# A change to a kernel

A Trainium2 kernel in raw Bass. Each change is traced through the code before it is run; then its result is given, and at the end why.

## The inputs

From the reference program:

~~~python
D_MODEL = 1024
BATCH = 1
SEQ = 256
DEPTH = 2
GRID_W = 64
MEM_LEN = 256
HEAD_DIM = 64
Q_BLOCK = 128
ROPE_THETA = 10000.0
LN_EPS = 1e-5
RMS_EPS = 1e-6
NA_HEADS = 4
NA_ROWS = 8
NA_COLS = 16
GQA_HEADS = 8
GQA_KV_HEADS = 2
GQA_GROUP = GQA_HEADS // GQA_KV_HEADS
MLA_HEADS = 4
MLA_Q_RANK = 256
MLA_KV_RANK = 128
MLA_NOPE = 64
MLA_ROPE = 32
MLA_V = 64
N_BRANCH = 3
A_WIDTH = NA_HEADS * HEAD_DIM
B_WIDTH = GQA_HEADS * HEAD_DIM
C_WIDTH = MLA_HEADS * MLA_V
IN_SPLITS = (A_WIDTH, A_WIDTH, A_WIDTH,
             B_WIDTH, GQA_KV_HEADS * HEAD_DIM, GQA_KV_HEADS * HEAD_DIM,
             MLA_Q_RANK, MLA_KV_RANK, MLA_ROPE,
             N_BRANCH * D_MODEL)
IN_COLS = sum(IN_SPLITS)
MEM_HEADS = 4
MEM_HEAD_DIM = D_MODEL // MEM_HEADS
D_FF = ((8 * D_MODEL // 3 + 127) // 128) * 128
N_EXPERTS = 8
TOP_K = 2
N_DENSE = (DEPTH + 1) // 2
N_MOE = DEPTH // 2
ALPHA = (2 * DEPTH) ** 0.25
BETA = (8 * DEPTH) ** -0.25
ATT_HEADS = D_MODEL // HEAD_DIM
MAX_REACH = 2048
def setup_inputs(seed=0):
    out = dict(first_inputs(seed))
    for name, value in second_inputs(seed + 1).items():
        if name != "x":
            out[name + "_2"] = value
    return out
def setup_inputs(seed=0):
    import zlib
    import numpy as np
    out = dict(_drawn_inputs(seed))
    spreads = {}
    factors = {'na_rpb': 2.83,
     'gqa_q_norm': 8.0,
     'gqa_k_norm': 8.0,
     'mla_q_norm': 4.377,
     'mla_kv_norm': 3.814,
     'ssm_a_re_2': 200.0,
     'ssm_glu_b_2': 8.0,
     'ssm_a_im_2': 30.76,
     'ssm_log_dt_2': 34.648,
     'ssm_b_re_2': 42.792,
     'ssm_b_im_2': 42.856,
     'ssm_c_re_2': 43.44,
     'ssm_c_im_2': 42.568}
    for name, (base, spread) in spreads.items():
        noise = np.random.default_rng([zlib.crc32(name.encode()), seed]).standard_normal(out[name].shape)
        drawn = base * np.exp(spread * noise) if base else spread * noise
        out[name] = jnp.asarray(drawn.astype(out[name].dtype))
    for name, factor in factors.items():
        out[name] = (out[name] * factor).astype(out[name].dtype)
    return out
~~~

## The kernel

This version passes the check below. Parts that the changes do not touch are left out, as marked.

~~~python
import itertools
from contextlib import ExitStack, contextmanager
import numpy as np
import concourse.bass as bass
from concourse import mybir
ALU = mybir.AluOpType
ACT = mybir.ActivationFunctionType
F32 = mybir.dt.float32
U32 = mybir.dt.uint32
AX = mybir.AxisListType
P = 128
T = 256
NT = T // P
D = 1024
KD = D // P
# ... lines 16 to 26 left out
D_FF = ((8 * D // 3 + 127) // 128) * 128
KF = D_FF // P
N_EXPERTS = 8
# ... lines 30 to 33 left out
Z_WIDTHS = [512, 512, 416, 512] + [512] * 6
# ... lines 35 to 43 left out
EVEN_IN, EVEN_OUT = 5120, 1536
# ... lines 45 to 52 left out
SLOT = 4096
NSLOT = 5
HID_CHUNKS = D_FF // 256
# ... lines 56 to 83 left out
class Line:
    def __init__(self, eng, sems):
        self.eng, self.sems = eng, sems
# ... lines 87 to 91 left out
    def at(self, name, count):
        return self.sems(name), self.value(name, count)
    def next(self, name, k=1):
        self.seen[name] = self.seen.get(name, 0) + k
        return self.at(name, self.seen[name])
    def passed(self, name, k=1):
        self.seen[name] = self.seen.get(name, 0) + k
    @contextmanager
    def loop(self, n, per):
        before = dict(self.seen)
# ... lines 102 to 114 left out
        self.next, self.uses = 0, [0] * n
        self.order = list(range(n))
    def emptied(self, b):
        return f"{self.name}{b}_emptied"
def program(nc, d, out, stop=None):
    ctx = ExitStack()
    with ctx:
# ... lines 122 to 124 left out
        def sems(name):
            if name not in sem_table:
                sem_table[name] = ctx.enter_context(nc.semaphore(name))
            return sem_table[name]
        weights = sb("weights", [P, NSLOT, SLOT])
        h = sb("h", [P, NT, D])
        hT = sb("hT", [P, KD, T])
        big_flat = sb("big", [P, NT * EVEN_IN])
        att = sb("att", [P, 6144])
        prob = sb("prob", [P, 2, NT, T])
        probT = sb("probT", [P, 2, NT, T])
# ... lines 136 to 151 left out
        gate = sb("gate", [P, NT, N_EXPERTS + 1])
# ... lines 153 to 165 left out
        headT = att[:, 0:4096]
        yT = att[:, 4096:6144].rearrange("p (k t) -> p k t", t=T)
        zn = big_flat[:, 0:NT * ZN].rearrange("p (t n) -> p t n", t=NT)
        gT = big_flat[:, NT * ZN:NT * ZN + 6144].rearrange("p (k t) -> p k t", t=T)
        m_prob = [buf.rearrange("p (h t n) -> p h t n", h=2, t=NT)
                  for buf in (prob[:, :, :, :].rearrange("p b t n -> p (b t n)"),
                              big_flat[:, NT * ZN + 6144:NT * ZN + 7168])]
        m_probT = probT[:, :, :, :].rearrange("p b t n -> p (b t n)").rearrange("p (h j n) -> p h j n", h=2, j=NT)
        cT = probT[:, :, :, :].rearrange("p b t n -> p (b t n)")[:, 0:768].rearrange("p (k t) -> p k t", t=T)
        rope_tmp = probT[:, :, :, :].rearrange("p b t n -> p (b t n)")[:, 768:1024]
        k_doubled = big_flat[:, NT * ZN + 6144:NT * ZN + 6656].rearrange("p (t n) -> p t n", t=NT)
        pe_doubled = big_flat[:, NT * ZN + 6656:NT * ZN + 6912].rearrange("p (t n) -> p t n", t=NT)
        bias_pair = bias[:, :, :, :]
        wide = big_flat[:, :].rearrange("p (t n) -> p t n", t=NT)
        ident = const[:, C_ID:C_ID + P]
# ... lines 181 to 186 stand in the diff
        few_T = att[:, 2048:2048 + KD * SLOTS].rearrange("p (k s) -> p k s", s=SLOTS)
        pick = att[:, 5120:5120 + NT * SLOTS].rearrange("p (t s) -> p t s", t=NT)
        hT_flat = hT[:, :, :].rearrange("p k t -> p (k t)")
        put_T = hT_flat[:, 0:PASSES * T].rearrange("p (q t) -> p q t", t=T)
        pick_gated = hT_flat[:, PASSES * T:PASSES * T + NT * SLOTS].rearrange("p (t s) -> p t s", t=NT)
        few_silu = head_gain[:, :].rearrange("p (b n) -> p b n", n=256)
        few_y = [buf.rearrange("p b t n -> p (b t n)") for buf in (prob, probT, bias)]
        hv = headT.rearrange("p (n t) -> p n t", t=T)
        mergedA = att[:, 0:2048].rearrange("p (t n) -> p t n", t=NT)
        ssm_b = att[:, 2048:3072].rearrange("p (c j n) -> p c j n", c=2, j=4)
        ssm_c = att[:, 3072:4096].rearrange("p (c j n) -> p c j n", c=2, j=SSM_TILES)
        rot_in = att[:, 0:1024].rearrange("p (c i t) -> p c i t", c=2, i=2)
        tmpA = att[:, 1024:1536].rearrange("p (i t) -> p i t", i=2)
        tmpB = att[:, 1536:2048].rearrange("p (i t) -> p i t", i=2)
        scanned = att[:, 4096:5120].rearrange("p (c i t) -> p c i t", c=2, i=2)
# ... lines 202 to 215 left out
        e_attT = att[:, 2048:4096].rearrange("p (k t) -> p k t", t=T)
        e_yT = att[:, 4096:5120].rearrange("p (k t) -> p k t", t=T)
        e_sig = att[:, 5120:6144].rearrange("p (k t) -> p k t", t=T)
        window = att[:, 4096:6144].rearrange("p (g s t) -> p g s t", g=4, s=NT)
        odd_T = big_flat[:, 4096:8192].rearrange("p (k t) -> p k t", t=T)
        y_out = big_flat[:, 0:2048].rearrange("p (t n) -> p t n", t=NT)
        ssm_v = [ssm_s[:, i, :] for i in range(16)]
        def e_queries(t):
            return (0, P) if t == 0 else (P, P + T)
        def table(col, n):
            return const[:, col:col + NT * n].rearrange("p (t n) -> p t n", t=NT)
        pair_mem = [ctx.enter_context(nc.psum_tensor(f"pair{i}", [P, NT, 512], F32)) for i in range(2)]
        bank_mem = [ctx.enter_context(nc.psum_tensor(f"bank{i}", [P, 512], F32)) for i in range(4)]
        pairs = Banks("pair", 2, pair_mem)
        banks = Banks("bank", 4, bank_mem)
# ... lines 231 to 236 stand in the diff
            return STAGES.index(stage) < n_stages
        PER_EXPERT = {"banks_filled": HID_CHUNKS * 2 + 2, "pair0_emptied": 7, "pair1_emptied": 6,
                      "bank0_emptied": 3, "bank1_emptied": 3, "bank2_emptied": 3, "bank3_emptied": 2,
                      "silu_done": HID_CHUNKS}
        for s in range(NSLOT):
            PER_EXPERT[f"slot{s}_landed"] = 16 * 4
            PER_EXPERT[f"slot{s}_used"] = 4
        EACH = {"banks_filled": N_EXPERTS * PER_EXPERT["banks_filled"]}
        EACH.update({k: N_EXPERTS * v for k, v in PER_EXPERT.items() if k.endswith("_emptied")})
        IN_FEW = {"banks_filled": N_GROUPS * (3 * HID_CHUNKS + HID_CHUNKS + 1 + 4 + 8 + 1 + 4),
# ... lines 247 to 251 left out
        def _(pe):
            L = Line(pe, sems)
            filled = [0]
            slot_owed = [None]
            filling = [None]
            def mm(o, lhsT, rhs, **flags):
                ins = pe.matmul(o, lhsT, rhs, **flags)
                if slot_owed[0] is not None:
                    ins.then_inc(sems(slot_owed[0]), 1)
                    slot_owed[0] = None
                return ins
            def mm_t(o, src, identity):
                return mm(o, src, identity, is_transpose=True, start=True, stop=True)
            def begin(ring, name, late=False, b=None):
                if b is None:
                    b = ring.order[ring.next % len(ring.order)]
                    ring.next += 1
                if ring.uses[b]:
                    pe.wait_ge(*L.at(ring.emptied(b), ring.uses[b]))
                ring.uses[b] += 1
                if not late:
                    filled[0] += 1
                jobs[name] = (ring, b, filled[0], ring.uses[b])
                return ring.views[b]
            def end_late(ins, name):
                ring, b, _, use = jobs[name]
                filled[0] += 1
                jobs[name] = (ring, b, filled[0], use)
                end(ins)
            def end(ins):
                ins.then_inc(sems("banks_filled"), 1)
            def emptied(name):
                ring, b, _, use = jobs[name]
                return L.at(ring.emptied(b), use)
# ... lines 286 to 301 left out
            def next_tile():
                n = tiles_used[0]
                tiles_used[0] += 1
                s = n % NSLOT
                pe.wait_ge(*L.at(f"slot{s}_landed", 16 * (n // NSLOT + 1)))
                return s
            def product(name, lhsT, k_tiles, widths, group):
                tiles = weight_tiles(k_tiles, widths, group)
                outs = []
                for c, k0, nk, w, _ in tiles:
                    s = next_tile()
                    n_out = -(-w // 512)
                    if k0 == 0:
                        outs = [begin(pairs, (name, c * n_out + i)) for i in range(n_out)]
# ... lines 316 to 326 left out
                    else:
                        ins.then_inc(sems(f"slot{s}_used"), 1)
            def entry(name, tname, src, widths, ready):
                ahead, tiles = [], []
                for t in range(NT):
                    pe.wait_ge(*L.next(ready))
# ... lines 333 to 355 left out
            def product_rows(name, lhsT, ready=None):
                tiles = []
                for t in range(NT):
                    o = begin(pairs, (name, t), late=True)
                    for c in range(2):
# ... lines 361 to 364 left out
                        for k in range(KD):
                            if ready and (t, c) == (0, 0) and k % 2 == 0:
                                pe.wait_ge(*L.next(ready))
# ... lines 368 to 399 left out
            def partial_product(outs, lhsT, nk, start, name=None):
                s = next_tile()
                for t in range(NT):
                    for k in range(nk):
                        ins = mm(outs[t], lhsT(k, t), weights[:, s, 512 * k:512 * k + 512],
                                 start=(start and k == 0), stop=(name is not None and k == nk - 1),
                                 skip_group_check=True)
                        if name is None and (t, k) == (NT - 1, nk - 1):
                            ins.then_inc(sems(f"slot{s}_used"), 1)
# ... lines 409 to 415 left out
            def hT_at(k, t):
                return hT[:, k, t * P:(t + 1) * P]
            def yT_at(k, t):
                return yT[:, k, t * P:(t + 1) * P]
            def heads(name, specs, filler=iter(()), steps=2, before=lambda i: None, behind=lambda i: None):
                n = len(specs)
                for i in range(n + 2):
# ... lines 423 to 443 left out
                    if i >= 2:
                        m = i - 2
                        qk, v, width, natural = specs[m]
                        pe.wait_ge(*emptied((name, "probT", m)))
# ... lines 448 to 499 left out
            def projected(l, branch, first, nk, ready):
                s = next_tile()
                pe.wait_ge(*emptied((("m", l), "value", ready)))
# ... lines 503 to 524 left out
            def mixer(l):
# ... lines 526 to 592 left out
                for i in range(PAIRS + 2):
# ... lines 594 to 622 left out
                    if i >= 2:
                        branch, m = branches[i - 2]
                        pe.wait_ge(*emptied((name, "probT", i - 2)))
# ... lines 626 to 646 left out
            def cross(l):
# ... lines 648 to 659 left out
                pe.wait_ge(*emptied((("hT", "mem", l), KD - 2)))
# ... lines 661 to 675 left out
            def down_product(name):
                outs = [begin(pairs, (name, "down", i)) for i in range(2)]
                k0 = 0
                for g, nk in enumerate(DOWN_GROUPS):
                    s = next_tile()
                    for i in range(2):
                        for t in range(NT):
                            for k in range(nk):
                                at = k * 1024 + 512 * i
                                ins = mm(outs[i][:, t, :], hidT[:, k0 + k, t * P:(t + 1) * P],
                                                weights[:, s, at:at + 512],
                                                start=(k0 + k == 0), stop=(k0 + k == KF - 1))
                        if g == len(DOWN_GROUPS) - 1 and i == 0:
                            end(ins)
                    ins.then_inc(sems(f"slot{s}_used"), 1)
                    k0 += nk
# ... lines 692 to 697 stand in the diff
                    rows_T(tname, t, h_at)
                    for c in range(2):
                        if t == 0:
                            tiles.append(next_tile())
                            outs.append(begin(pairs, (name, "up", c), late=True))
                        s = tiles[c]
                        for i in range(2):
                            for part in range(2):
                                for k in range(KD):
                                    if (c, i, part) == (0, 0, 0) and k % 4 == 0:
                                        pe.wait_ge(*emptied((tname, t, k // 4)))
                                    at = k * 512 + part * 256 + i * P
                                    ins = mm(outs[c][:, i, part * T + t * P:part * T + (t + 1) * P],
                                             weights[:, s, at:at + P], hT_at(k, t), start=(k == 0), stop=(k == KD - 1))
                        if t == 1:
# ... lines 713 to 737 stand in the diff
                                ins = mm(outs[t][:, i, :], hidT[:, k0 + k, t * P:(t + 1) * P],
                                         weights[:, s, at:at + 512], start=(k0 + k == 0), stop=False)
                    ins.then_inc(sems(f"slot{s}_used"), 1)
                    k0 += nk
                last, tiles = DOWN_GROUPS[together:], []
                for t in range(NT):
                    for i in range(2):
                        jobs[name, "down", t, i] = jobs[name, "down", t]
                        k1 = k0
                        for g, nk in enumerate(last):
# ... lines 748 to 753 stand in the diff
                                         weights[:, s, at:at + 512], start=False, stop=(k1 + k == KF - 1))
                            k1 += nk
                            if (t, i) == (1, 1) and g < len(last) - 1:
                                ins.then_inc(sems(f"slot{s}_used"), 1)
                        end_late(ins, (name, "down", t, i))
                slot_owed[0] = f"slot{s}_used"
            def ffn_body(name):
                for c in range(HID_CHUNKS + 1):
                    if c < HID_CHUNKS:
                        s = next_tile()
                        o = begin(pairs, (name, "up", c))
                        for t in range(NT):
                            for k in range(KD):
                                ins = mm(o[:, t, :], hT_at(k, t), weights[:, s, k * 512:(k + 1) * 512],
                                                start=(k == 0), stop=(k == KD - 1))
                        end(ins)
                        slot_owed[0] = f"slot{s}_used"
                    if c:
                        pe.wait_ge(*emptied((name, "up", c - 1)))
                        o = begin(banks, (name, "hidT", c - 1))
                        for i in range(2):
                            for t in range(NT):
                                at = (i * NT + t) * P
                                ins = mm_t(o[:, at:at + P], hid[:, (c - 1) % 2, t, i * P:(i + 1) * P], ident)
                        end(ins)
                pe.wait_ge(*emptied((name, "hidT", HID_CHUNKS - 1)))
                pe.wait_ge(*emptied((name, "hidT", HID_CHUNKS - 2)))
                down_product(name)
# ... lines 782 to 810 left out
            def few_tile(row, s):
                pe.wait_ge(*L.at(f"slot{s}_landed", 16 * (rounds[s] + few_count(row, s))))
            rounds = {}
            def few_group(g):
# ... lines 815 to 822 left out
                for c in range(HID_CHUNKS):
                    shared, owns = few_slots(first_row + c)
                    few_tile(first_row + c, shared)
                    for q, own in enumerate(owns):
# ... lines 827 to 829 left out
                        for k, j, ins in quads(o, lambda k: few_T[:, k, q * P:(q + 1) * P], KD, shared, own, 0, 512,
                                               first=SHARED if final else 0):
                            if final and (k, j) == (KD - 1, SHARED):
                                ins.then_inc(sems(f"slot{shared}_used"), 1)
                            if not final and (k, j) == (KD - 1, SHARED - 1):
                                ins.then_inc(sems(f"slot{own}_used"), 1)
# ... lines 836 to 842 left out
                outs = [[whole[q][:, i, :] for i in range(2)] for q in range(2)]
                outs.append([begin(banks, names[2][i], late=True)[:, :] for i in range(2)])
                k0 = 0
                for n, nk in enumerate(FEW_DOWN):
                    last = n == len(FEW_DOWN) - 1
                    if last:
                        for i in range(2):
                            pe.wait_ge(*emptied(("few_hidT", g, HID_CHUNKS - 1, i)))
# ... lines 851 to 853 left out
                    for q, own in enumerate(owns):
                        few_tile(row, own)
                        for i in range(2):
                            def part(k):
                                at = (k0 + k) * SLOTS + q * P
                                return few_hidT[:, at:at + P]
                            final = q == PASSES - 1
                            for k, j, ins in quads(outs[q][i], part, nk, shared, own, 512 * i, 1024, (n == 0, last),
                                                   first=SHARED if final else 0):
                                if (i, k) == (1, nk - 1) and j == (SHARED if final else SHARED - 1):
                                    ins.then_inc(sems(f"slot{shared if final else own}_used"), 1)
# ... lines 865 to 903 left out
            def moe():
# ... lines 905 to 919 left out
                with pe.If(largest < FEW + 1):
# ... lines 921 to 930 left out
                    pe.sem_inc(sems("banks_filled"), to_come("banks_filled", IN_FEW["banks_filled"]))
                    for s in range(2):
                        more = ALL_ROUNDS - few_count(FEW_ROWS - 2 + s, s)
                        pe.sem_inc(sems(f"slot{s}_landed"), 16 * more)
                        pe.sem_inc(sems(f"slot{s}_used"), more)
# ... lines 936 to 938 left out
                with pe.Else():
                    for s in range(NSLOT):
                        pe.wait_ge(*L.at(f"slot{s}_landed", 16 * (rounds[s] + 1)))
                        pe.sem_inc(sems(f"slot{s}_used"), 1)
# ... lines 943 to 945 left out
                    for i in range(2):
                        ring, b, _, _ = jobs[("ffn", 1), "down", i]
                        pe.wait_ge(*L.at(ring.emptied(b), ring.uses[b]))
                    pe.wait_ge(*L.at(f"slot{(tiles_used[0] - 1) % NSLOT}_used", tiles_used_at(0)))
                    for s in range(NSLOT):
                        pe.sem_inc(sems(f"slot{s}_landed"), 16 * (ALL_ROUNDS - EACH_ROUNDS))
                        pe.sem_inc(sems(f"slot{s}_used"), ALL_ROUNDS - EACH_ROUNDS)
                    if to_come("banks_filled", EACH["banks_filled"]):
                        pe.sem_inc(sems("banks_filled"), to_come("banks_filled", EACH["banks_filled"]))
# ... lines 955 to 962 left out
            def ffn(l):
                if l == 0:
                    dense_ffn(("ffn", 0), ("hT", "ffn", l))
                else:
                    pe.wait_ge(*L.next("router_landed", 16))
                    o = begin(pairs, ("router", l), late=True)
                    for t in range(NT):
                        pe.wait_ge(*L.next("normed"))
                        rows_T(("hT", "ffn", l), t, h_at)
                        for k in range(KD):
                            if k % 4 == 0:
                                pe.wait_ge(*emptied((("hT", "ffn", l), t, k // 4)))
# ... lines 975 to 978 left out
            def even():
# ... lines 980 to 1037 left out
                def outputs(b):
                    pe.wait_ge(*L.next("re_ready"))
                    pe.wait_ge(*L.next("im_ready"))
                    for part in range(2):
                        for i in range(2):
                            j = 2 * b + i
                            q0, f = 32 * (j % 4), j // 4
                            ins = mm(y[q0:q0 + 32, f // 2, f % 2 * T:(f % 2 + 1) * T], ssm_c[:, part, j, :],
                                     ssm_state[b % 2][:, part, i, :], start=(part == 0), stop=(part == 1),
                                     skip_group_check=True)
# ... lines 1048 to 1126 left out
                for t in range(NT):
                    o = begin(pairs, ("eo", t), late=True)
                    for part, (src, nk) in enumerate(((e_yT, 4), (e_attT, KD))):
                        for c in range(2):
# ... lines 1131 to 1134 left out
                            for k in range(nk):
                                if (t, part, c) == (0, 1, 0) and k % 4 == 0:
                                    pe.wait_ge(*L.next("att_gated"))
                                ins = mm(o[:, c, :], src[:, k, t * P:(t + 1) * P], weights[:, s, k * 512:(k + 1) * 512],
                                         start=(part == 0 and k == 0), stop=(part == 1 and k == nk - 1),
                                         skip_group_check=True)
# ... lines 1141 to 1144 left out
                            elif t == 1:
                                ins.then_inc(sems(f"slot{s}_used"), 1)
            def odd():
# ... lines 1148 to 1166 left out
                kept = []
                for t in range(NT):
                    o = begin(pairs, ("do", t), late=True)
                    for c in range(2):
                        jobs["do", t, c] = jobs["do", t]
                        for k in range(16):
# ... lines 1173 to 1179 left out
                            if t == 1 and k == 7:
                                ins.then_inc(sems(f"slot{s}_used"), 1)
# ... lines 1182 to 1195 left out
        def consumer(L):
            def filled(name):
                return L.at("banks_filled", jobs[name][2])
            def bank(name):
                ring, b, _, _ = jobs[name]
                return ring.views[b], sems(ring.emptied(b))
            def emptied(name):
                ring, b, _, use = jobs[name]
                return L.at(ring.emptied(b), use)
# ... lines 1205 to 1208 left out
        def _(ve):
# ... lines 1210 to 1212 left out
            def link(ins):
                ins.then_inc(sems("vector_step"), 1)
                ve.wait_ge(*L.next("vector_step"))
# ... lines 1216 to 1237 left out
            def norm_slot():
# ... lines 1239 to 1242 left out
                else:
                    ve.wait_ge(*L.next(f"norm_par{s}_landed", 16))
# ... lines 1245 to 1298 left out
            def rope(x1, x2, d1, d2, cos, sin, t1, t2, done):
# ... lines 1300 to 1304 left out
                return ve.tensor_tensor(d2, d2, t2, ALU.add).then_inc(sems(done), 1)
            def heads(name, n, store, scale=1.0, mask=None, weight=None, behind=lambda i: None):
                for i in range(n + 2):
                    if i < n:
# ... lines 1309 to 1311 left out
                        if mask is not None:
                            if i >= 2:
                                ve.wait_ge(*filled((name, "probT", i - 2)))
# ... lines 1315 to 1344 left out
            def mixer(l):
# ... lines 1346 to 1434 left out
                for i in range(PAIRS + 2):
                    if i < PAIRS:
# ... lines 1437 to 1439 left out
                        if i < PAIRS_A:
                            for hh in range(2):
                                ve.wait_ge(*L.next(f"bias{hh}_landed", 16))
# ... lines 1443 to 1579 left out
            def few_sum(g, row=None):
                for t in range(NT):
                    for i in range(2):
# ... lines 1583 to 1585 left out
                        ve.tensor_tensor(hc, hc, o[:, :], ALU.add).then_inc(free, 1)
# ... lines 1587 to 1590 left out
            def moe(row):
                ve.wait_ge(*filled((("hT", "ffn", 1), 1, 1)))
# ... lines 1593 to 1616 left out
                with ve.Else():
# ... lines 1618 to 1620 left out
                    for i in range(2):
                        ring, b, _, use = jobs[("ffn", 1), "down", i]
# ... lines 1623 to 1631 left out
            def ffn_body(name, col):
                for c in range(HID_CHUNKS + 1):
                    if c < HID_CHUNKS:
                        ve.wait_ge(*L.next("silu_done"))
                        ve.wait_ge(*filled((name, "up", c)))
                        o, free = bank((name, "up", c))
                        ve.tensor_tensor(hid[:, c % 2, :, :], silu[:, c % 2, :, :], o[:, :, 256:512], ALU.mult)\
                          .then_inc(free, 1)
                    if c:
                        copy((name, "hidT", c - 1), hidT[:, 2 * c - 2:2 * c, :],
                             lambda o: o[:, :].rearrange("p (k t) -> p k t", t=T))
                for i in range(2):
                    ve.wait_ge(*filled((name, "down", i)))
                    o, free = bank((name, "down", i))
                    for t in range(NT):
# ... lines 1647 to 1654 stand in the diff
                    ve.tensor_tensor(hidT[:, 2 * c:2 * c + 2, :], silu[:, c % 2, :, :], o[:, :, 256:512], ALU.mult)\
                      .then_inc(free, 1)
                ssm_params()
                g, b = norm_slot()
                for t in range(NT):
                    o, free = bank((name, "down", t))
                    for i in range(2):
                        ve.wait_ge(*filled((name, "down", t, i)))
                        hc = h[:, t, 512 * i:512 * i + 512]
                        ins = ve.tensor_tensor(hc, hc, o[:, i, :], ALU.add)
                        if i == 0:
                            link(ins)
                        else:
                            ins.then_inc(free, 1)
                            ve.wait_ge(*emptied((name, "down", t)))
                        ins = ve.bn_stats(stats[:, t, i, :], hc)
                    link(ins)
                    row_norm(t, g, b)
                rows_normed()
            def ffn(l):
                if l == 0:
                    ve.wait_ge(*filled((("hT", "ffn", l), 1, 1)))
# ... lines 1677 to 1687 left out
            def even():
                ssm()
                attention()
                g_att, _ = norm_slot()
                g_odd, _ = norm_slot()
# ... lines 1693 to 1765 left out
            def ssm_params():
# ... lines 1767 to 1779 left out
                ve.tensor_tensor(x, x, k, ALU.subtract).then_inc(sems("ssm_phase"), 1)
# ... lines 1781 to 1797 left out
            def ssm():
# ... lines 1799 to 1819 left out
                for b in range(SSM_TILES // 2):
# ... lines 1821 to 1852 left out
                    ve.tensor_tensor(sr, sr, tmpA, ALU.subtract).then_inc(sems("re_ready"), 1)
# ... lines 1854 to 1862 left out
            def odd():
# ... lines 1864 to 1877 left out
                g, _ = norm_slot()
                for t in range(NT):
                    o, _ = bank(("do", t))
# ... lines 1881 to 1908 left out
        def _(act):
            L = Line(act, sems)
            filled, bank, emptied = consumer(L)
            def transposed(name, m):
                act.wait_ge(*filled((name, "probT", m)))
# ... lines 1914 to 1918 left out
            def streamed(where):
                for product in ended_in.get(where, ()):
                    act.wait_ge(*filled(product))
                    o, free = bank(product)
                    act.activation(beside(product), o[:, :, :], ACT.Copy).then_inc(free, 1)
            def exps(name, n, scale, masked):
                for i in range(n + 1):
# ... lines 1926 to 1929 left out
                    ring, b, _, _ = jobs[(name, "score", i)]
# ... lines 1931 to 1952 left out
            def row_copies(name, t):
                for j in range(2):
                    act.wait_ge(*filled((name, t, j)))
                    o, free = bank((name, t, j))
                    act.activation(hT[:, 4 * j:4 * j + 4, t * P:(t + 1) * P],
                                   o[:, :].rearrange("p (k t) -> p k t", t=P), ACT.Copy).then_inc(free, 1)
            def rows(name, roots=1):
                for t in range(NT):
                    for _ in range(roots):
                        row_root(t)
                    row_copies(name, t)
            def ffn_body(name):
                for c in range(HID_CHUNKS):
# ... lines 1966 to 1971 stand in the diff
                    act.wait_ge(*filled(job))
                    o, free = bank(job)
                    act.activation(dst, view(o), func).then_inc(free, 1)
                for c, (at, w) in enumerate(((0, 512), (512, 512), (1024, 416))):
                    evac((("z", l), c), zn[:, :, at:at + w], view=lambda o: o[:, :, 0:w])
                    if c == 1:
                        root(0, 10)
                root(10, 12)
                for j in range(2):
# ... lines 1981 to 1995 left out
                for i in range(PAIRS + 1):
                    if i < PAIRS:
                        ring, b, _, _ = jobs[(name, "score", i)]
# ... lines 1999 to 2002 left out
                        for hh in range(2):
                            for t in range(NT):
                                p = m_prob[i % 2][:, hh, t, :]
                                low, total = e_min[:, i % 2, hh, t:t + 1], e_sum[:, i % 2, hh, t:t + 1]
# ... lines 2007 to 2013 left out
                    if i:
                        act.wait_ge(*filled((name, "probT", i - 1)))
# ... lines 2016 to 2018 left out
                        act.activation(m_probT, o.rearrange("p h (j n) -> p h j n", j=NT), ACT.Copy).then_inc(free, 1)
# ... lines 2020 to 2031 left out
            rows(("hT", "mix", 0))
            for l in range(DEPTH):
                if on(f"mix{l}"):
                    mixer(l)
                    row_root(0)
                    if on(f"mem{l}"):
                        copies(("memT", l), big_flat[:, 2048:4096].rearrange("p (k t) -> p k t", t=T), range(0, KD, 2))
                    row_root(1)
                if on(f"mem{l}"):
                    exps(("x", l), MEM_HEADS, MEM_HD ** -0.5, False)
# ... lines 2042 to 2048 stand in the diff
                        act.wait_ge(*L.next("top_gap"))
                        act.activation(rstd[:, :, 1], rstd[:, :, 0], ACT.Exp).then_inc(sems("second_exp"), 1)
                        act.wait_ge(*L.next("count_ready"))
                        largest = act.value_load(most_i[0:1, 0:1], min_val=0, max_val=T)
                        with act.If(largest < FEW + 1):
                            for g in range(N_GROUPS):
                                for c in range(HID_CHUNKS):
                                    for q in range(PASSES):
                                        act.wait_ge(*filled(("few_up", g, c, q)))
                                        o, _ = bank(("few_up", g, c, q))
                                        act.activation(few_silu[:, (PASSES * c + q) % 4, :], o[:, 0:256], ACT.Silu)\
# ... lines 2060 to 2063 left out
            if on("even"):
# ... lines 2065 to 2118 left out
                for i in range(n + 1):
# ... lines 2120 to 2128 left out
                    if i:
                        act.wait_ge(*filled(("et", i - 1)))
                        o, free = bank(("et", i - 1))
                        act.activation(e_probT[(i - 1) % 2], o[:, :, 0:3 * P], ACT.Copy).then_inc(free, 1)
# ... lines 2133 to 2135 left out
                for half in range(2):
                    g = e_gT[:, 4 * half:4 * half + 4, :]
                    act.activation(g, g, ACT.Silu).then_inc(sems("gates_silu"), 1)
# ... lines 2139 to 2148 left out
        def _(gp):
# ... lines 2150 to 2154 left out
            def norm_params():
# ... lines 2156 to 2161 left out
                gp.dma_start(norm_par[:, n % 2, :, :].rearrange("p a n -> p (a n)"),
                             d["norms"][n:n + 1, :].to_broadcast([P, 2 * D])).then_inc(sems(f"norm_par{n % 2}_landed"), 16)
# ... lines 2164 to 2169 left out
            for l in range(DEPTH):
                if on(f"mix{l}"):
# ... lines 2172 to 2175 left out
                    for m in range(PAIRS_A):
                        if m or l:
                            gp.wait_ge(*emptied((("m", l - (m == 0)), "score", (m - 1) % PAIRS_A)))
                        for hh in range(2):
                            gp.dma_start(bias[:, hh, :, :], d["bias"][l, 2 * m + hh].rearrange("p (t k) -> p t k", t=NT))\
                              .then_inc(sems(f"bias{hh}_landed"), 16)
# ... lines 2182 to 2189 left out
            if on("even"):
                gp.wait_ge(*L.at("normed", NT * 6 + 1))
                gp.dma_start(att[:, 2048:4096], d["ssm_w"]).then_inc(sems("ssm_w_landed"), 16)
# ... lines 2193 to 2200 left out
                def rotate(t):
# ... lines 2202 to 2206 left out
                    t1, t2 = [ta.rearrange("p i t -> p (i t)")[:, 256 * i:256 * i + 256].rearrange("p (n w) -> p n w", w=8)
# ... lines 2208 to 2214 left out
                    gp.tensor_tensor(x2, x2, t2, ALU.add).then_inc(sems("e_rotated"), 1)
                    gp.wait_ge(*L.next("e_rotated"))
                for b in range(SSM_TILES // 2):
# ... lines 2218 to 2224 left out
                    gp.tensor_tensor(ssm_state[b % 2][:, 1, :, :], ta, tb, ALU.add).then_inc(sems("im_ready"), 1)
# ... lines 2226 to 2228 left out
            if on("odd"):
                gp.wait_ge(*L.at("row_summed", NT))
                gp.dma_start(att[:, 4096:6144], d["window"]).then_inc(sems("window_landed"), 16)
# ... lines 2232 to 2234 left out
        def _(sp):
# ... lines 2236 to 2241 left out
            def into(s, before, src, width):
                if before:
                    sp.wait_ge(*L.at(f"slot{s}_used", before))
                sp.dma_start(weights[:, s, 0:width], src).then_inc(sems(f"slot{s}_landed"), 16)
# ... lines 2246 to 2248 left out
            def expert(up, down):
                for c in range(HID_CHUNKS):
                    load(up[:, c * 4096:(c + 1) * 4096], 4096)
                k0 = 0
# ... lines 2253 to 2335 left out
    out, at = np.empty((P, k // P * n), w.dtype), 0
    starts = [sum(widths[:c]) for c in range(len(widths))]
    for c, k0, nk, width, off in weight_tiles(k // P, widths, group):
# ... lines 2339 to 2365 left out
    for at, rot in ((C_COSB, HD), (C_COSC, ROPE_C)):
# ... lines 2367 to 2465 left out
~~~

## The check

Each version is built for the chip and then run in the instruction-level simulator with its race detector on. The run must end, and the outputs must be finite and agree with the reference within bounds. A version can fail by a data race, a semaphore race, a deadlock, NaN or inf, wrong values, a read of memory that it has not written, or a refusal by the build. The simulator fills memory that was never written with NaN and refuses most reads of bytes that still belong to an earlier tile.

## Change 1, to the kernel above

~~~diff
--- before.py
+++ after.py
@@ -181,6 +181,12 @@
         hidT = big_flat[:, 0:KF * T].rearrange("p (k t) -> p k t", t=T)
         hid = big_flat[:, KF * T:KF * T + 1024].rearrange("p (b t n) -> p b t n", b=2, t=NT)
         silu = att[:, 0:1024].rearrange("p (b t n) -> p b t n", b=2, t=NT)
+        spare = (att[:, 1024:4096], att[:, 4096:6144], big_flat[:, KF * T + 2048:KF * T + 3072])
+        token_sums = big_flat[:, KF * T:KF * T + 2048].rearrange("p (i k t) -> p i k t", i=4, t=P)
+        tile_sums = [[spare[0][:, 1024 * i:1024 * i + 1024].rearrange("p (k n) -> p k n", n=256) for i in range(3)],
+                     [v.rearrange("p (k n) -> p k n", n=256) for v in (spare[1][:, 0:1024], spare[1][:, 1024:2048], spare[2])]]
+        kept = prob[:, :, :, :].rearrange("p b t n -> p (b t) n")
+        crossed = probT[:, :, :, :].rearrange("p b t n -> p (b t) n")
         few_hidT = big_flat[:, 0:KF * SLOTS]
         few_hid = big_flat[:, KF * SLOTS:KF * SLOTS + 2 * PASSES * 256].rearrange("p (b q n) -> p b q n", b=2, q=PASSES)
         h_rows = att[:, 0:2048].rearrange("p (t n) -> p t n", t=NT)
@@ -231,6 +237,7 @@
         jobs, tiles_used = {}, [0]
         ended_in = {}
         block = ctx.enter_context(nc.Block())
+        first_ffn_tile = len(Z_WIDTHS) + 2 + 3 + 2 + 4 + 4
         STAGES = ["emb", "mix0", "mem0", "ffn0", "mix1", "mem1", "ffn1", "even", "odd"]
         n_stages = len(STAGES) if stop is None else STAGES.index(stop) + 1
         def on(stage):
@@ -692,6 +699,7 @@
                 pe.wait_ge(*L.at(f"slot{s}_used", tiles_used_at(s)))
                 pe.sem_inc(sems("banks_filled"), 1)
             def dense_ffn(name, tname):
+                assert tiles_used[0] == first_ffn_tile
                 outs, tiles = [], []
                 for t in range(NT):
                     pe.wait_ge(*L.next("normed"))
@@ -713,25 +721,47 @@
                             end_late(ins, (name, "up", c))
                             slot_owed[0] = f"slot{s}_used"
                 for c in range(2, HID_CHUNKS):
-                    s = next_tile()
-                    o = begin(pairs, (name, "up", c))
+                    seven_products(name, c)
+                dense_down(name)
+            def seven_products(name, c):
+                s = next_tile()
+                o = begin(pairs, (name, "up", c), late=True)
+                regions = {"Y": o[:, 0, 0:256], "V": o[:, 0, 256:512], "Z": o[:, 1, 0:256], "W": o[:, 1, 256:512]}
+                tile = weights[:, s, :].rearrange("p (k n) -> p k n", n=512)
+                t1, t2, t4 = tile_sums[c % 2]
+                def one(label, region, tokens, block, start):
+                    jobs[name, "up", c, label] = jobs[name, "up", c]
                     for i in range(2):
-                        for part in range(2):
-                            for k in range(KD):
-                                at = k * 512 + part * 256 + i * P
-                                ins = mm(o[:, i, part * T:(part + 1) * T], weights[:, s, at:at + P], hT[:, k, :],
-                                         start=(k == 0), stop=(k == KD - 1))
-                    end(ins)
-                    slot_owed[0] = f"slot{s}_used"
-                pe.wait_ge(*emptied((name, "up", HID_CHUNKS - 1)))
-                dense_down(name)
+                        for k in range(KD // 2):
+                            ins = mm(regions[region][:, i * P:(i + 1) * P], block[:, k, i * P:(i + 1) * P], tokens(k),
+                                     start=(start and k == 0), stop=(k == KD // 2 - 1), skip_group_check=True)
+                    end_late(ins, (name, "up", c, label))
+                def part(j, t):
+                    return lambda k: hT_at(KD // 2 * j + k, t)
+                def total(i):
+                    return lambda k: token_sums[:, i, k, :]
+                one(1, "Y", part(0, 0), tile[:, 0:4, 0:256], True)
+                one(2, "W", part(1, 0), tile[:, 4:8, 0:256], True)
+                pe.wait_ge(*L.next("sums_ready"))
+                one(5, "Z", total(0), t1, True)
+                one(4, "V", part(1, 1), t4, True)
+                pe.wait_ge(*L.next("first_kept"))
+                one(6, "Y", total(1), t2, False)
+                pe.wait_ge(*L.next("fifth_kept"))
+                one(3, "Z", total(3), tile[:, 4:8, 256:512], False)
+                pe.wait_ge(*L.next("sixth_kept"))
+                one(7, "Y", total(2), tile[:, 0:4, 256:512], False)
+                jobs[name, "up", c] = jobs[name, "up", c, 7]
+                slot_owed[0] = f"slot{s}_used"
             def dense_down(name):
-                outs = [begin(pairs, (name, "down", t), late=True) for t in range(NT)]
+                outs = []
                 together = len(DOWN_GROUPS) - 4
                 k0 = 0
                 for nk in DOWN_GROUPS[:together]:
                     s = next_tile()
                     for t in range(NT):
+                        if k0 == 0:
+                            outs.append(begin(pairs, (name, "down", t), late=True))
                         for i in range(2):
                             for k in range(nk):
                                 at = k * 1024 + 512 * i
@@ -748,6 +778,8 @@
                             if (t, i) == (0, 0):
                                 tiles.append(next_tile())
                             s = tiles[g]
+                            if (t, i) == (0, 0) and k1 + nk == KF:
+                                pe.wait_ge(*emptied((name, "up", HID_CHUNKS - 1)))
                             for k in range(nk):
                                 at = k * 1024 + 512 * i
                                 ins = mm(outs[t][:, i, :], hidT[:, k1 + k, t * P:(t + 1) * P],
@@ -1647,8 +1679,59 @@
                         hc = h[:, t, 512 * i:512 * i + 512]
                         ins = ve.scalar_tensor_tensor(hc, o[:, t, :], gate[:, t, col], hc, ALU.mult, ALU.add)
                     ins.then_inc(free, 1)
+            def sums_of_tokens():
+                a11, a12, a21, a22 = [hT[:, 4 * j:4 * j + 4, t * P:(t + 1) * P] for t in range(NT) for j in range(2)]
+                s1, s2, s3, s4 = [token_sums[:, i, :, :] for i in range(4)]
+                link(ve.tensor_tensor(s1, a21, a22, ALU.add))
+                link(ve.tensor_tensor(s2, s1, a11, ALU.subtract))
+                ve.tensor_tensor(s3, a11, a21, ALU.subtract)
+                ve.tensor_tensor(s4, a12, s2, ALU.subtract)
+            def sums_of_tile(c):
+                n = first_ffn_tile + c
+                ve.wait_ge(*L.at(f"slot{n % NSLOT}_landed", 16 * (n // NSLOT + 1)))
+                tile = weights[:, n % NSLOT, :].rearrange("p (k n) -> p k n", n=512)
+                b11, b12 = tile[:, 0:4, 0:256], tile[:, 0:4, 256:512]
+                b21, b22 = tile[:, 4:8, 0:256], tile[:, 4:8, 256:512]
+                t1, t2, t4 = tile_sums[c % 2]
+                link(ve.tensor_tensor(t1, b12, b11, ALU.subtract))
+                ve.tensor_tensor(b12, b22, b12, ALU.subtract)
+                link(ve.tensor_tensor(t2, b22, t1, ALU.subtract))
+                ve.tensor_tensor(t4, b21, t2, ALU.subtract).then_inc(sems("sums_ready"), 1)
+                ve.wait_ge(*L.next("sums_ready"))
+            def crossed_chunk(name, c):
+                o, free = bank((name, "up", c))
+                y, z, w = o[:, 0, 0:256], o[:, 1, 0:256], o[:, 1, 256:512]
+                p1, p5, p4, p6 = [kept[:, i, :] for i in range(4)]
+                c11, c21, c12, c22 = [crossed[:, i, :] for i in range(4)]
+                ve.wait_ge(*filled((name, "up", c, 2)))
+                ve.wait_ge(*L.next("first_kept"))
+                ve.tensor_tensor(c11, p1, w, ALU.add).then_inc(sems("gate_summed"), 1)
+                L.passed("gate_summed")
+                if c + 1 < HID_CHUNKS:
+                    sums_of_tile(c + 1)
+                ve.wait_ge(*L.next("fifth_kept"))
+                ve.wait_ge(*L.next("fourth_kept"))
+                ve.wait_ge(*L.next("sixth_kept"))
+                ve.wait_ge(*filled((name, "up", c, 7)))
+                ve.tensor_tensor(c21, p4, y, ALU.add).then_inc(sems("gate_summed"), 1)
+                L.passed("gate_summed")
+                ve.tensor_tensor(c12, p6, z, ALU.add)
+                link(ve.tensor_tensor(c22, p5, y, ALU.add))
+                for t, up in enumerate((c12, c22)):
+                    ve.wait_ge(*L.next("silu_done"))
+                    ins = ve.tensor_tensor(hidT[:, 2 * c:2 * c + 2, t * P:(t + 1) * P],
+                                           silu[:, c % 2, t, :].rearrange("p (i n) -> p i n", n=P),
+                                           up.rearrange("p (i n) -> p i n", n=P), ALU.mult)
+                ins.then_inc(free, 1)
             def dense_ffn(name):
                 for c in range(HID_CHUNKS):
+                    if c == 2:
+                        ve.wait_ge(*emptied((("hT", "ffn", 0), 1, 1)))
+                        sums_of_tokens()
+                        sums_of_tile(2)
+                    if c >= 2:
+                        crossed_chunk(name, c)
+                        continue
                     ve.wait_ge(*L.next("silu_done"))
                     ve.wait_ge(*filled((name, "up", c)))
                     o, free = bank((name, "up", c))
@@ -1966,6 +2049,29 @@
                     act.wait_ge(*filled((name, "up", c)))
                     o, _ = bank((name, "up", c))
                     act.activation(silu[:, c % 2, :, :], o[:, :, 0:256], ACT.Silu).then_inc(sems("silu_done"), 1)
+            def crossed_chunk(name, c):
+                o, _ = bank((name, "up", c))
+                def keep(i, label, region, done):
+                    act.wait_ge(*filled((name, "up", c, label)))
+                    act.activation(kept[:, i, :], region, ACT.Copy).then_inc(sems(done), 1)
+                def gate(t):
+                    act.wait_ge(*L.next("gate_summed"))
+                    act.activation(silu[:, c % 2, t, :], crossed[:, t, :], ACT.Silu).then_inc(sems("silu_done"), 1)
+                keep(0, 1, o[:, 0, 0:256], "first_kept")
+                gate(0)
+                if c > 2:
+                    act.wait_ge(*emptied((name, "up", c - 1)))
+                keep(1, 5, o[:, 1, 0:256], "fifth_kept")
+                keep(2, 4, o[:, 0, 256:512], "fourth_kept")
+                keep(3, 6, o[:, 0, 0:256], "sixth_kept")
+                gate(1)
+            def dense_ffn(name):
+                for c in range(2):
+                    act.wait_ge(*filled((name, "up", c)))
+                    o, _ = bank((name, "up", c))
+                    act.activation(silu[:, c % 2, :, :], o[:, :, 0:256], ACT.Silu).then_inc(sems("silu_done"), 1)
+                for c in range(2, HID_CHUNKS):
+                    crossed_chunk(name, c)
             def mixer(l):
                 name = ("m", l)
                 def evac(job, dst, func=ACT.Copy, view=lambda o: o[:, :]):
@@ -2042,7 +2148,7 @@
                     rows(("hT", "ffn", l))
                 if on(f"ffn{l}"):
                     if l == 0:
-                        ffn_body(("ffn", l))
+                        dense_ffn(("ffn", l))
                         ssm_params()
                         rows(("hT", "mix", 1))
                     else:
~~~

### Trace

1. Hunks in order.
- Views: `spare`, `token_sums`, `tile_sums` over `att` and `big`; `kept` over `prob`; `crossed` over `probT`.
- `first_ffn_tile` is a constant, 10+2+3+2+4+4 = 25.
- PE `dense_ffn` asserts it. Chunks 2..10 go to `seven_products`, which uses pair PSUM in regions Y, V, Z, W and waits on `sums_ready`, `first_kept`, `fifth_kept`, `sixth_kept`.
- `dense_down` begins its pairs later and moves the wait on the last chunk.
- VectorE gets `sums_of_tokens`, `sums_of_tile` and `crossed_chunk`, with `gate_summed`.
- ScalarE gets `crossed_chunk` and its own `dense_ffn`, called in place of `ffn_body`.

2. Sizes. D_FF = 2816, so KF = 22 and HID_CHUNKS = 11. `hidT` is columns 0..5632 of `big`, `token_sums` 5632..7680, and `spare[2]` 7680..8704. The tensor has 10240 columns, so nothing overlaps. In `att`, `silu` takes 0..1024, and the tile sums take 1024..4096 and 4096..6144. `kept` and `crossed` are four rows of 256 each, which matches 2*2*256. All bounds hold.

3. Is the algebra right? With a[t][j] and b as coded: S1=a21+a22, S2=S1-a11, S3=a11-a21, S4=a12-S2; t1=b12-b11, t2=b22-t1, t4=b21-t2, and b12 becomes b22-b12. The products are P1=a11·b11, P2=a12·b21, P5=S1·t1, P4=a22·t4, P6=S2·t2, P3=S4·b22, P7=S3·T3. The intended results are c11=P1+P2, c21=P4+(P1+P6+P7), c12=(P1+P6)+(P5+P3), c22=P5+(P1+P6+P7). These are the correct identities, provided that Y accumulates P1+P6+P7 and Z accumulates P5+P3.

4. In-place write of b12. `link(t1)` finishes before `ve.tensor_tensor(b12, b22, b12, ...)`. PE reads b12 only in product 7, after `sums_ready`. Products 1 and 2, issued earlier, read b11 and b21, which VectorE never writes. The slot is released by the first matmul after product 7, which follows `sums_ready`, so VectorE's reads precede the refill. Parity buffers: `sums_of_tile(c + 1)` overwrites chunk c-1's buffers after `filled((name, "up", c, 2))`, and PE is past chunk c-1 by then. Ordered.

5. Token sums. VectorE waits for the last ScalarE row copy, `emptied((("hT", "ffn", 0), 1, 1))`. S1 and S2 are linked before they are read. S3 and S4 precede the `sums_ready` increment on VectorE's in-order queue. Nothing rewrites hT until the next rows. Fine.

6. Handshakes, chunk 2. ScalarE keeps P1 and increments `first_kept`. VectorE forms c11 and raises `gate_summed` to 1, and ScalarE's silu raises `silu_done`. VectorE prepares tile 3. PE does 5, 4, 6, then passes `fifth_kept` for 3 and `sixth_kept` for 7. ScalarE keeps 5, 4 and 6; VectorE then forms c21, c12 and c22; `gate(1)` follows, and the last multiply empties the pair. At chunk 3, rows 1..3 of `kept` are guarded by `emptied((name, "up", c - 1))`. Row 0 is guarded by the previous `gate(1)`, whose `gate_summed` came after c11. No cycle appears, and chunk 10 skips only the next tile's sums.

7. Down projection. Chunks 9 and 10 own the two pairs. `begin` for t=0 waits for chunk 9, so hidT columns k<20 exist; `begin` for t=1 waits for chunk 10. The first group for t=0 stays below k=20, and the final group waits explicitly. Closed by `pe.wait_ge(*emptied((name, "up", HID_CHUNKS - 1)))`.

8. Operands. Each VectorE add has one SBUF input and one PSUM input, within the one-PSUM-input limit. Matmul outputs are 128 fp32 columns inside one bank. `end_late` gives every label its own `banks_filled` count, in PE order.

9. Do the written bits survive until the accumulating products? A pair is `[P, NT, 512]` F32, so `o[:, 0, :]` is one 2 KiB bank holding Y and V, and `o[:, 1, :]` is another holding Z and W. The Trainium skill's PSUM page says that a starting matmul clears the bits of the whole 2 KiB bank over the quadrants written, and that a matmul without start overwrites where the bit is clear.
- Product 1, i=0, k=0 starts at Y columns 0..127. At i=1, k=0 the start at 128..255 clears the bits of 0..127 again. The data stays.
- Product 2 starts in bank 1. Product 5 then starts there twice: after i=1 only Z columns 128..255 have set bits, and 0..127 are clear.
- Product 4 starts twice in bank 0, at V (256..383, then 384..511). All of Y's bits are now clear.
- Product 6, `one(6, "Y", total(1), t2, False)`: k=0 overwrites Y with S2·t2's first term, and k=1..3 add. Y holds P6, not P1+P6.
- Product 3 on Z: columns 0..127 are overwritten and give P3 alone; 128..255 give P5+P3.
- Product 7 adds onto set bits, so Y = P6+P7.

10. Effect. c21 and c22 lack P1, c12 lacks P1, and half of c12 also lacks P5. P1 is a full half-K product of the gate weights, so the error is of the size of the result itself. It hits chunks 2..10, that is 18 of 22 hidden tiles. Only c11 is right, because P1 was copied out and W completed. `skip_group_check=True` removes the check that might have refused this grouping. Values stay finite.

11. Could the banks also collide? ScalarE's `keep(2, 4, o[:, 0, 256:512], ...)` reads V after product 4, while product 6 writes Y in the same bank after waiting only for `first_kept`. Likewise VectorE reads W while product 5 writes Z, and ScalarE reads Y while product 4 may write V. Addresses are disjoint, but the page counts same bank and quadrant as a collision. If the race detector works by bank rather than by bytes, this would be reported first. The printed material does not settle its granularity.

12. Weighing. The handshakes, slots, spaces and algebra hold. The loss of the bits before products 6 and 3 is certain on every schedule. The bank overlaps depend on timing and on the granularity of the detector. The forecast is finite wrong values, with a bank conflict as the main alternative.

Verdict before the run: it gives wrong values (chance of passing: 17 in 100).

### Result

The version failed with a data race.

~~~text
PsumBankConflict: PSUM bank conflict (core 0): PE WRITE(pair0) and the earlier Activation READ(pair0) both use PSUM bank 0, partitions 0-31, and nothing orders them: the earlier instruction is Activation instruction #101 and engine PE is only synchronized with Activation instructions through #100.
Prior Instruction I-10712 : ACT Activation wait:S[banks_filled]>=115 out=[dt.float32@prob_set:[[1024, 128], [1, 256]]] in=[dt.float32@pair0_set:[[1024, 128], [1, 256]], 0, 1, 0] func=ActivationFunctionType.Copy  update:S[first_kept]++1
Current Instruction I-1213 :  PE Matmult out=[dt.float32@pair0_set+256:[[1024, 128], [1, 128]]] in=[dt.float32@hT_set+1152:[[2048, 128], [1, 128]], dt.float32@att_set+3072:[[6144, 128], [1, 128]]] start_tensor_calc=True stop_tensor_calc=False tile_size=(128, 128) tile_position=(0, 0) 
~~~

## Trying a fix

Step 11 found it: Activation #101, `keep(0, 1, ...)`, reads pair0, while product 4's I-1213 writes column 256 of that bank before the `first_kept` wait. The same bank needs `fourth_kept` before product 6; W's read needs `gate_summed` before product 5. Step 9's cleared bits need mending too.

~~~diff
--- before.py
+++ after.py
@@ -735,5 +735,5 @@
                         for k in range(KD // 2):
                             ins = mm(regions[region][:, i * P:(i + 1) * P], block[:, k, i * P:(i + 1) * P], tokens(k),
-                                     start=(start and k == 0), stop=(k == KD // 2 - 1), skip_group_check=True)
+                                     start=(start and (i, k) == (0, 0)), stop=(k == KD // 2 - 1), skip_group_check=True)
                     end_late(ins, (name, "up", c, label))
                 def part(j, t):
@@ -744,7 +744,10 @@
                 one(2, "W", part(1, 0), tile[:, 4:8, 0:256], True)
                 pe.wait_ge(*L.next("sums_ready"))
-                one(5, "Z", total(0), t1, True)
-                one(4, "V", part(1, 1), t4, True)
+                pe.wait_ge(*L.next("gate_summed"))
+                L.passed("gate_summed")
+                one(5, "Z", total(0), t1, False)
                 pe.wait_ge(*L.next("first_kept"))
+                one(4, "V", part(1, 1), t4, False)
+                pe.wait_ge(*L.next("fourth_kept"))
                 one(6, "Y", total(1), t2, False)
                 pe.wait_ge(*L.next("fifth_kept"))
~~~

Every PE write now follows the other engines' last read of its bank. Each bank gets one start, so V and Z overwrite clear bits while products 6, 3 and 7 add onto set ones. PE counts both `gate_summed` increments of a chunk. No cycle appears: c11 needs only products 1 and 2, and keep 4 only product 4 after keep 5. The remaining risks are a race in left-out lines and rounding of the rearranged sums, both less likely than a pass. Chance of passing: 82 in 100.

The patched version passed the check.

The run confirms that the patched version passes in the simulator; it was not run on a chip. The patch cures the conflict and gives up overlap: product 5 now waits for c11, product 4 for the copy of Y, and product 6 for the copy of V. The waits and the single start per bank went in together, so no run tested either alone, and the need for the second rests on the written-bit rule. The printed lines show no other place to mend.

## Why change 1 failed

The PSUM page of the Trainium skill judges accesses of two engines by bank and 32-partition quadrant, so the disjoint columns of Y and V do not help, nor do those of Z and W. Before the change one `end(ins)` closed all writes of a chunk, and `begin` waited for the pair to be emptied before the next write, so no bank was written while it was read.

The second rule is the zero region: a start clears the written bits of the whole bank over the quadrants written, and a later product without start then overwrites where the bit is clear.

A chip would be exposed too. The PSUM page gives `PSUM_COLLISION` and wrong read data when the accesses overlap, and nothing orders these. Whether they would overlap in time was not run.

The trace in hindsight. Step 12 went wrong, in ranking. Step 11 had the reported pair, "ScalarE reads Y while product 4 may write V", then left it open because "The printed material does not settle its granularity", and step 12 called the overlaps timing-dependent. The PSUM page says to guard by bank × quadrant, not by address. The check includes a race detector, which needs only a missing order: the late `first_kept` wait shows that at chunk 2, before any output is compared. The wrong values were certain arithmetically, but would be met only at the end.

Step 9's lost bits follow from the page's zero-region rule and the printed starts; no run shows them alone. The patched version lacks that fault: `start=(start and (i, k) == (0, 0))`, with products 5 and 4 called with `False`, leaves one start per bank and chunk.

Step 8 is also inaccurate: `ve.tensor_tensor(s1, a21, a22, ALU.add)` and the tile sums have two SBUF inputs and none in PSUM.

To carry over. When a change puts several separately read products in one PSUM bank, check that every two accesses of that bank by different engines that share a 32-partition quadrant are ordered, whatever the columns, and rank an unordered pair above wrong values at the output.
